# A change to a kernel

A Trainium2 kernel in Tile. Each change is traced through the code before it is run; then its result is given, and at the end why.

## The inputs

From the reference program:

~~~python
D_MODEL = 1024
BATCH = 1
SEQ = 1024
DEPTH = 1
CHUNK = 64
Q_BLOCK = 128
SB_HEADS = 8
SB_HEAD_DIM = 64
SB_WIDTH = SB_HEADS * SB_HEAD_DIM
HG_HEADS = 4
HG_HEAD_DIM = 128
HG_WIDTH = HG_HEADS * HG_HEAD_DIM
N_BRANCH = 2
D_FF = 4 * D_MODEL
IN_COLS = 3 * SB_WIDTH + 4 * HG_WIDTH + N_BRANCH * D_MODEL
EPS = 1e-6
kernel_name = "hybrid_stickbreak_hgrn2_gated_merge"
_drawn_inputs = setup_inputs
def setup_inputs(seed: int = 0) -> dict:
    key = jax.random.key(seed)
    ks = jax.random.split(key, 14)
    f32 = jnp.float32
    def nrm(k, shape, fan_in):
        return jax.random.normal(k, shape, f32) * (fan_in ** -0.5)
    return {
        "x": jax.random.normal(ks[0], (BATCH, SEQ, D_MODEL), f32),
        "norm1_g": 1.0 + 0.05 * jax.random.normal(ks[1], (DEPTH, D_MODEL), f32),
        "w_in": nrm(ks[2], (DEPTH, D_MODEL, IN_COLS), D_MODEL),
        "b_gate": 0.05 * jax.random.normal(ks[3], (DEPTH, N_BRANCH * D_MODEL), f32),
        "lb_logits": 0.5 * jax.random.normal(ks[4], (DEPTH + 1, HG_WIDTH), f32),
        "hg_norm_g": 1.0 + 0.05 * jax.random.normal(ks[5], (DEPTH, HG_WIDTH), f32),
        "w_o_sb": nrm(ks[6], (DEPTH, SB_WIDTH, D_MODEL), SB_WIDTH),
        "w_o_hg": nrm(ks[7], (DEPTH, HG_WIDTH, D_MODEL), HG_WIDTH),
        "w_out": nrm(ks[8], (DEPTH, D_MODEL, D_MODEL), D_MODEL),
        "norm2_g": 1.0 + 0.05 * jax.random.normal(ks[9], (DEPTH, D_MODEL), f32),
        "w_ff1": nrm(ks[10], (DEPTH, D_MODEL, D_FF), D_MODEL),
        "w_ff2": nrm(ks[11], (DEPTH, D_FF, D_MODEL), D_FF),
        "final_g": 1.0 + 0.05 * jax.random.normal(ks[12], (D_MODEL,), f32),
    }
def setup_inputs(seed=0):
    import zlib
    import numpy as np
    out = dict(_drawn_inputs(seed))
    spreads = {}
    factors = {'b_gate': 6.422, 'lb_logits': 2.921, 'hg_norm_g': 3.533}
    for name, (base, spread) in spreads.items():
        noise = np.random.default_rng([zlib.crc32(name.encode()), seed]).standard_normal(out[name].shape)
        drawn = base * np.exp(spread * noise) if base else spread * noise
        out[name] = __import__('jax').numpy.asarray(drawn.astype(out[name].dtype))
    for name, factor in factors.items():
        out[name] = (out[name] * factor).astype(out[name].dtype)
    return out
~~~

## The kernel

This version passes the check below. Parts that the changes do not touch are left out, as marked.

~~~python
from collections import deque
from contextlib import ExitStack
import concourse.bass as bass
import concourse.tile as tile
from concourse import mybir
from concourse._compat import with_exitstack
from concourse.masks import make_identity
F32 = mybir.dt.float32
F32R = mybir.dt.float32r
I32 = mybir.dt.int32
U8 = mybir.dt.uint8
AF = mybir.ActivationFunctionType
ALU = mybir.AluOpType
AX = mybir.AxisListType
PSUM = bass.MemoryType.PSUM
NOSYNC = mybir.DependencyInfo(mybir.DependencyClass.NoSync, mybir.DependencyReason.DATA)
P = 128
T = 1024
D = 1024
NT = T // P
KT = D // P
SBW = 512
HGW = 512
NHS = 8
DHS = 64
NHG = 4
FF = 4096
NG = FF // 512
EPS = 1e-6
C_Q, C_K, C_V = 0, 512, 1024
C_F, C_I, C_QH, C_GH = 1536, 2048, 2560, 3072
C_GA, C_GB = 3584, 4608
# ... lines 33 to 50 left out
):
    nc = tc.nc
    X = x[0]
    OUT = out[0]
    W_IN, W_OSB, W_OHG, W_OUT = w_in[0], w_o_sb[0], w_o_hg[0], w_out[0]
    W_F1, W_F2 = w_ff1[0], w_ff2[0]
    N_FULL, N_HALF = 40, 10
    AHEAD = 2
    cpool = ctx.enter_context(tc.tile_pool(name="consts", bufs=1))
    small = ctx.enter_context(tc.tile_pool(name="small", bufs=2))
    spool = ctx.enter_context(tc.tile_pool(name="slots", bufs=N_FULL))
    hpool = ctx.enter_context(tc.tile_pool(name="halves", bufs=N_HALF))
    wpool = ctx.enter_context(tc.tile_pool(name="wts", bufs=2))
    psum = ctx.enter_context(tc.tile_pool(name="psum", bufs=8, space=PSUM))
    def slot(name, dt=F32):
        return spool.tile([P, 1024], dt, tag="s", name=name)
    def slot_n(name, n, dt=F32):
        if n <= 512:
            return hpool.tile([P, 512], dt, tag="h", name=name)
        return slot(name, dt)
    def bank(name):
        return psum.tile([P, 512], F32, tag="p", name=name)
    class Lane:
        def __init__(self):
            self.ends = []
            self.last = None
            self.gates = ()
    lanes = {"main": Lane(), "fill": Lane()}
    cur = ["main"]
    def after(ins, earlier):
        if earlier is not None and earlier.ins is not ins.ins:
            tc.add_manual_dep(ins.ins, earlier.ins.name, NOSYNC, reason="issue order")
        return ins
    def open_block(name):
        cur[0] = name
        lane = lanes[name]
        lane.gates = (lane.last,)
        if name == "main":
            lane.ends.append(lane.last)
        else:
            ends = lanes["main"].ends
            lane.gates += tuple(ends[-AHEAD : len(ends) - AHEAD + 1])
    def pe(ins):
        lane = lanes[cur[0]]
        for g in lane.gates:
            after(ins, g)
        lane.last = ins
        return ins
    def matmul(*a, **k):
        return pe(nc.tensor.matmul(*a, **k))
    def transpose(dst, src):
        return pe(nc.tensor.transpose(dst, src, ident))
    last_load = [None]
    def load(dst, src):
        last_load[0] = after(nc.sync.dma_start(dst, src), last_load[0])
    hold = [None]
    def hi_copy(dst, src):
        after(nc.scalar.copy(dst, src), hold[0])
    def lo_sub(dst, src, hi):
        return nc.vector.tensor_tensor(out=dst, in0=src, in1=hi.bitcast(F32), op=ALU.subtract)
    def hi_lo(h, l, src):
        hi_copy(h, src)
        return lo_sub(l, src, h)
    def mul(out, a, b):
        nc.vector.tensor_tensor(out=out, in0=a, in1=b, op=ALU.mult)
    def halves():
        return ((i, slice(i * 512, (i + 1) * 512)) for i in range(2))
    ident = cpool.tile([P, P], F32, tag="ident", name="ident")
    make_identity(nc, ident)
    expo = cpool.tile([P, NT], F32, tag="expo", name="expo")
    nc.gpsimd.memset(expo, -0.5)
    xt = []
    def load_x(tb):
        xt.append(slot(f"x{tb}"))
        load(xt[tb], X[tb * P : (tb + 1) * P, :])
    for tb in range(2):
        load_x(tb)
    NPR = 44
    prow = slot_n("prow", P)[0:NPR, 0:P]
    r0 = 0
    for src, n in (
        (norm1_g[0], 8),
        (norm2_g[0], 8),
        (b_gate[0], 16),
        (lb_logits[0], 4),
        (lb_logits[1], 4),
        (hg_norm_g[0], 4),
    ):
        load(prow[r0 : r0 + n, :], src.rearrange("(a b) -> a b", b=P))
        r0 += n
    for tb in (2, 3):
        load_x(tb)
    pt = bank("ppar")
    pe(nc.tensor.transpose(pt[:, :NPR], prow, ident[:NPR, :NPR]))
    prm = cpool.tile([P, NPR], F32, tag="prm", name="prm")
    nc.vector.tensor_copy(prm, pt[:, :NPR])
    G1, G2, BG, LB0, LB1, HGN = 0, 8, 16, 32, 36, 40
    lb = cpool.tile([P, 4], F32, tag="lb", name="lb")
    oml = cpool.tile([P, 4], F32, tag="oml", name="oml")
    lmx = small.tile([P, 4], F32, tag="lmx", name="lmx")
    le = small.tile([P, 8], F32, tag="le", name="le")
    def lower_bounds():
        nc.vector.tensor_tensor(
            out=lmx, in0=prm[:, LB0 : LB0 + 4], in1=prm[:, LB1 : LB1 + 4], op=ALU.max
        )
        for j in range(2):
            nc.vector.tensor_tensor(
                out=le[:, 4 * j : 4 * j + 4],
                in0=prm[:, LB0 + 4 * j : LB0 + 4 * j + 4],
                in1=lmx,
                op=ALU.subtract,
            )
        nc.scalar.activation(le, le, AF.Exp)
        nc.vector.tensor_tensor(out=lmx, in0=le[:, 0:4], in1=le[:, 4:8], op=ALU.add)
        nc.vector.reciprocal(lmx, lmx)
        mul(lb, le[:, 0:4], lmx)
        nc.vector.tensor_scalar(
            out=oml, in0=lb, scalar1=-1.0, scalar2=1.0, op0=ALU.mult, op1=ALU.add
        )
    def inv_rms(ssq, n, inv, name):
        y = small.tile([P, n], F32, tag=f"rs_y{n}", name=f"{name}_y", bufs=4)
        nc.gpsimd.tensor_scalar(
            out=ssq, in0=ssq, scalar1=inv, scalar2=EPS, op0=ALU.mult, op1=ALU.add
        )
        nc.gpsimd.tensor_tensor(out=y, in0=ssq, in1=expo[:, :n], op=ALU.pow)
        return y
    last_evac, last_sq = [None], [None]
    def token_rstd(src, name, scr):
        ssq = small.tile([P, 1], F32, tag="ssq1", name=f"{name}_ss", bufs=4)
        last_sq[0] = after(
            nc.scalar.activation(scr, src, AF.Square, accum_out=ssq), last_evac[0]
        )
        return inv_rms(ssq, 1, 1.0 / D, name)
    class Acts:
        def __init__(self, name):
            self.name = name
            self.t = {}
        def make(self, half, kp):
            self.t[half, kp] = (
                slot(f"{self.name}h{half}{kp}", F32R),
                slot(f"{self.name}l{half}{kp}", F32R),
            )
            return self.t[half, kp]
        def mov(self, kt, half):
            h, l = self.t[half, kt // 2]
            c = (kt % 2) * 512
            return h[:, c : c + 512], l[:, c : c + 512]
        def stat(self, kt, tb):
            h, l = self.t[tb // 4, kt // 2]
            c = (kt % 2) * 512 + (tb % 4) * P
            return h[:, c : c + P], l[:, c : c + P]
    def norm_transpose(acts, half, src, gain0, name, lane):
        for kp in range(KT // 2):
            hi, lo = acts.make(half, kp)
            for j, cs in halves():
                kt = 2 * kp + j
                pb = bank(f"{name}t{half}{kt}")
                open_block(lane)
                for b in range(4):
                    transpose(
                        pb[:, b * P : (b + 1) * P],
                        src[4 * half + b][:, kt * P : (kt + 1) * P],
                    )
                g = prm[:, gain0 + kt : gain0 + kt + 1]
                last_evac[0] = nc.scalar.activation(hi[:, cs], pb, AF.Identity, scale=g)
                nc.vector.scalar_tensor_tensor(
                    out=lo[:, cs],
                    in0=pb,
                    scalar=g,
                    in1=hi[:, cs].bitcast(F32),
                    op0=ALU.mult,
                    op1=ALU.subtract,
                )
                yield
    class Quads:
        def __init__(self):
            self.raw, self.hl, self.s1 = {}, {}, []
        @staticmethod
        def part(t, pr, n):
            return t.rearrange("p (k t) -> p k t", k=2)[:, :, pr * P : (pr + n) * P]
        def fill(self, pr, src, name):
            banks = []
            for kp in range(KT // 2):
                if pr == 0:
                    for q in range(2):
                        self.raw[q, kp] = slot(f"{name}q{q}{kp}")
                pb = bank(f"{name}t{pr}{kp}")
                open_block("fill")
                for q in range(2):
                    for j in range(2):
                        kt, b = 2 * kp + j, 2 * q + j
                        transpose(
                            pb[:, b * P : (b + 1) * P],
                            src[2 * pr + q][:, kt * P : (kt + 1) * P],
                        )
                banks.append(pb)
                self.leave(pr, 0, kp, pb)
                self.split(1 + kp // 2, kp % 2, self.raw[0, kp], pr, 1)
            for kp in range(KT // 2):
                self.leave(pr, 1, kp, banks[kp])
        def leave(self, pr, q, kp, pb):
            last_evac[0] = after(
                nc.scalar.copy(
                    self.part(self.raw[q, kp], pr, 1),
                    pb[:, q * 256 : (q + 1) * 256].rearrange("p (k t) -> p k t", k=2),
                ),
                last_evac[0],
            )
        def split(self, i, kp, src, pr=0, n=4):
            if (i, kp) not in self.hl:
                self.hl[i, kp] = tuple(slot(f"sq{n_}{i}{kp}", F32R) for n_ in "hl")
            h, l = (self.part(t, pr, n) for t in self.hl[i, kp])
            self.last_lo = hi_lo(h, l, self.part(src, pr, n))
        def sums(self, pr, n, first=True, then=True):
            r = self.raw
            def tt(out, a, b, op):
                after(
                    nc.vector.tensor_tensor(
                        out=self.part(out, pr, n),
                        in0=self.part(a, pr, n),
                        in1=self.part(b, pr, n),
                        op=op,
                    ),
                    self.last_lo,
                )
# ... lines 276 to 285 left out
        def sum_form(self, i):
            r = self.raw
            src = {
                6: (r[0, 0], r[0, 1]),
                5: self.s1,
                7: (r[1, 0], r[1, 1]),
                4: (r[1, 2], r[1, 3]),
                3: (r[0, 2], r[0, 3]),
            }[i]
            for kp in range(2):
                self.split(i, kp, src[kp])
        def form(self, i, k, c0=0, n=512):
            h, l = self.hl[i, k // 2]
            c = (k % 2) * 512 + c0
            return h[:, c : c + n], l[:, c : c + n]
    class Unit:
        def __init__(self, name, pieces, wide=False):
            self.name = name
            self.pieces = pieces
            self.wide = wide
            self.raw = None
            self.hl = None
        def load(self):
            if self.raw is not None:
                return
            self.raw = []
            for i, dmas in enumerate(self.pieces):
                r = wpool.tile([P, 1024], F32, tag="raw", name=f"{self.name}r{i}")
                for lo_c, n, src in dmas:
                    kt = src.shape[1]
                    dst = r.rearrange("p (k c) -> p k c", k=kt)
                    load(dst[:, :, lo_c : lo_c + n], src)
                self.raw.append(r)
        def split(self):
            if self.hl is not None:
                return
            self.load()
            self.hl = []
            for i, r in enumerate(self.raw):
                if self.wide:
                    h = slot(f"{self.name}h{i}", F32R)
                    l = slot(f"{self.name}l{i}", F32R)
                else:
                    h = wpool.tile([P, 1024], F32R, tag="whi", name=f"{self.name}h{i}")
                    l = wpool.tile([P, 1024], F32R, tag="wlo", name=f"{self.name}l{i}")
                hi_lo(h, l, r)
                self.hl.append((h, l))
    def cols_unit(name, parts):
        dmas, c = [], 0
        for mat, c0, n in parts:
            dmas.append((c, n, mat[:, c0 : c0 + n].rearrange("(k p) c -> p k c", p=P)))
            c += n
        return Unit(name, [dmas])
    class Stream:
        def __init__(self, eager=False):
            self.eager = eager
            self.jobs = []
            self.pos = 0
            self.gen = None
        def add(self, units, body):
            self.jobs.append((units, body))
            return len(self.jobs)
        def _start(self):
            units, body = self.jobs[self.pos]
            for u in units:
                u.split()
            if self.pos > 0 or self.eager:
                self.prefetch()
            self.gen = body()
        def prefetch(self):
            nxt = []
            for us, _ in self.jobs[self.pos + 1 :]:
                nxt += [u for u in us if u.hl is None]
                if len(nxt) >= 2:
                    break
            if nxt:
                nxt[0].split()
            if len(nxt) > 1:
                nxt[1].load()
        def step(self):
            if self.gen is None:
                if self.pos >= len(self.jobs):
                    return False
                self._start()
            open_block("fill")
            if next(self.gen, StopIteration) is StopIteration:
                self.gen = None
                self.pos += 1
            return True
        def advance(self, n, upto):
            for _ in range(n):
                if self.pos >= upto or not self.step():
                    return
        def finish(self, upto):
            while self.pos < upto:
                if not self.step():
                    return
    st = Stream()
    def three(ps, wh, wl, xh, xl, first, last, goes_on=False):
        matmul(ps, wh, xh, start=first, stop=False, skip_group_check=goes_on)
        matmul(ps, wh, xl, start=False, stop=False, skip_group_check=goes_on)
        matmul(ps, wl, xh, start=False, stop=last, skip_group_check=goes_on)
    def proj_half(ps, hl, mov, nk, half, wcol=lambda k: k * P):
        wh, wl = hl
        for kt in range(nk):
            c = wcol(kt)
            xh, xl = mov(kt, half)
            three(ps, wh[:, c : c + P], wl[:, c : c + P], xh, xl, kt == 0, kt == nk - 1)
            if kt % 2 == 1:
                yield
    def proj_jobs(group, acts):
        def body():
            for half in range(2):
                for name, unit, ep in group:
                    ps = bank(f"{name}_{half}")
                    yield from proj_half(ps, unit.hl[0], acts.mov, KT, half)
                    ep(ps, half)
        return st.add([u for _, u, _ in group], body)
    def token_steps(name, unit, acts, tbs, epilogue):
        for tb in tbs:
            ps = bank(f"{name}_{tb}")[:, 0:256]
            for kt in range(KT):
                sh, sl = acts.stat(kt, tb)
                wh, wl = unit.hl[kt // 4]
                cs = slice((kt % 4) * 256, (kt % 4 + 1) * 256)
                three(ps, sh, sl, wh[:, cs], wl[:, cs], kt == 0, kt == KT - 1)
                if kt == 3:
                    yield
            epilogue(ps, tb)
            yield
    def wide_unit(name, mat, c0):
        return Unit(
            name,
            [
                [
                    (
                        0,
                        256,
                        mat[k * 512 : (k + 1) * 512, c0 : c0 + 256].rearrange(
                            "(k p) c -> p k c", p=P
                        ),
                    )
                ]
                for k in range(2)
            ],
            wide=True,
        )
    xn = Acts("xn")
    def norm1_half(half):
        for b in range(4):
            t = xt[4 * half + b]
            r = token_rstd(t, f"n1_{half}{b}", slot(f"n1scr{half}{b}"))
            nc.vector.tensor_scalar(out=t, in0=t, scalar1=r, scalar2=None, op0=ALU.mult)
    vt, qk, osb = {}, {}, {}
    def v_epilogue(quad):
        def ep(ps, tb):
            if tb % 2 == 0:
                vt[quad, tb // 2] = slot(f"V{quad}_{tb // 2}", F32R)
            V = vt[quad, tb // 2].rearrange("p (t h s d) -> p t h s d", t=2, h=4, s=2)
            src = ps.rearrange("p (h d) -> p h d", h=4)
            hi_lo(V[:, tb % 2, :, 0, :], V[:, tb % 2, :, 1, :], src)
        return ep
    def v_stat(h, tb):
        c = ((tb % 2) * 4 + h % 4) * P
        return vt[h // 4, tb // 2][:, c : c + P]
    def qk_epilogue(h):
        def ep(ps, half):
            if half == 0:
                qk[h] = tuple(slot(f"{n}{h}", F32R) for n in ("QH", "QL", "KS"))
            QH, QL, KS = qk[h]
            cs = slice(half * 512, (half + 1) * 512)
            hi_copy(KS[0:64, cs], ps[64:128])
            hi_copy(QH[0:64, cs], ps[0:64])
            lo_sub(KS[64:128, cs], ps[64:128], KS[0:64, cs])
            lo_sub(QL[0:64, cs], ps[0:64], QH[0:64, cs])
            for Q in (QH, QL):
                nc.gpsimd.dma_start(Q[64:128, cs].bitcast(F32), Q[0:64, cs].bitcast(F32))
        return ep
    def v_unit(quad):
        return wide_unit(f"wv{quad}", W_IN, C_V + quad * 256)
    def v_job(quad):
        unit = v_unit(quad)
        return st.add(
            [unit], lambda: token_steps(f"pjv{quad}", unit, xn, range(NT), v_epilogue(quad))
        )
    def qk_item(h):
        u = cols_unit(f"wqk{h}", [(W_IN, C_Q + h * DHS, DHS), (W_IN, C_K + h * DHS, DHS)])
        return f"pjqk{h}", u, qk_epilogue(h)
    def first_job():
        name, u_qk, ep = qk_item(0)
        u_v = v_unit(0)
        def body():
            v_ep = v_epilogue(0)
            for half in range(2):
                ps = bank(f"{name}_{half}")
                yield from proj_half(ps, u_qk.hl[0], xn.mov, KT, half)
                ep(ps, half)
                if half == 0:
                    u_v.split()
                    yield
                    st.prefetch()
                yield from token_steps("pjv0", u_v, xn, range(4 * half, 4 * half + 4), v_ep)
        return st.add([u_qk, u_v], body)
    j_qk = {0: first_job()}
    for h in range(1, NHS):
        j_qk[h] = proj_jobs([qk_item(h)], xn)
        if h == 4:
            v_job(1)
    QB_ORDER = (7, 0, 6, 1, 5, 2, 4, 3)
    items = [(h, qb) for h in range(NHS) for qb in QB_ORDER]
    zs, wTt, seen = {}, {}, {}
    lastsel = [None]
    def scores(h, qb):
        open_block("main")
        nk = (qb + 1) * P
        QH, QL, KS = qk[h]
        bt, rm = slot_n(f"bt{h}_{qb}", nk), slot_n(f"rm{h}_{qb}", nk)
        for s0 in range(0, nk, 512):
            m = min(nk - s0, 512)
            n = max(m, 256)
            z = bank(f"z{h}_{qb}_{s0}")
            for i, Q in enumerate((QH, QL)):
                matmul(
# ... lines 509 to 513 left out
                )
            c0, e = int(s0 == 0), m - (s0 + m == nk)
            nc.scalar.activation(
                rm[:, s0 + c0 - 1 : s0 + m - 1], z[:, c0:m], AF.Sigmoid, scale=-0.125
            )
            nc.scalar.activation(bt[:, s0 : s0 + e], z[:, :e], AF.Sigmoid, scale=0.125)
        lastsel[0] = nc.gpsimd.memset(bt[:, nk - 1 : nk], 0.0)
        zs[h, qb] = (bt, rm)
    bits = cpool.tile([P, 1024], U8, tag="bits", name="bits")
    nc.gpsimd.memset(bits, 0)
    nc.vector.tensor_copy(bits[:, 1024 - P - 1 : 1023], ident)
    def weights(h, qb):
        nk = (qb + 1) * P
        bt, rm = zs[h, qb]
        rr = rm[:, : nk - 1][:, ::-1]
        nc.vector.tensor_tensor_scan(
            out=rr,
            data0=rr,
            data1=bits[:, 1024 - nk : 1023][:, ::-1],
            initial=0.0,
            op0=ALU.mult,
            op1=ALU.max,
        )
        mul(bt[:, : nk - 1], bt[:, : nk - 1], rm[:, : nk - 1])
    def turn(h, qb):
        open_block("main")
        bt, rm = zs.pop((h, qb))
        qc, par = qb // 2, qb % 2
# ... lines 542 to 552 left out
        tiles = wTt[h, qc]
        qs = slice(par * P, (par + 1) * P)
        if par == 0:
            for t in tiles[-1]:
                after(nc.gpsimd.memset(t[:, (nkb - 1) % 4, qs].bitcast(F32), 0.0), lastsel[0])
        for i, (th, tl) in enumerate(tiles):
            n = min(qb + 1 - 4 * i, 4)
            if n <= 0:
                continue
            pw = bank(f"pw{h}_{qb}_{i}")
            for kb in range(n):
                s0 = (4 * i + kb) * P
# ... lines 565 to 568 left out
        seen[h, qc] = seen.get((h, qc), 0) + 1
        return (h, qc) if seen[h, qc] == 2 else None
    def values(h, qc):
        open_block("main")
        tiles = wTt.pop((h, qc))
        nkb = 2 * qc + 2
        po = bank(f"po{h}_{qc}")[:, 0:256]
        for kb in range(nkb):
            for i in range(2):
# ... lines 578 to 597 left out
    def hg_slot(h, key, half):
        if half == 0:
            hg[h, key] = slot(f"{key}{h}")
        return hg[h, key][:, half * 512 : (half + 1) * 512]
    def f_epilogue(h):
        def ep(ps, half):
            pp, k = hg_slot(h, "pp", half), hg_slot(h, "k", half)
            nc.scalar.activation(k, ps, AF.Sigmoid, scale=-1.0)
            nc.scalar.activation(pp, ps, AF.Sigmoid)
            nc.vector.tensor_scalar(
                out=k, in0=k, scalar1=oml[:, h : h + 1], scalar2=None, op0=ALU.mult
            )
            nc.vector.tensor_scalar(
                out=pp,
                in0=pp,
                scalar1=oml[:, h : h + 1],
                scalar2=lb[:, h : h + 1],
                op0=ALU.mult,
                op1=ALU.add,
            )
        return ep
    def i_job(h):
        unit = wide_unit(f"wi{h}", W_IN, C_I + h * P)
        def ep(ps, tb):
            for j in range(2):
                if tb == 0:
                    hg[h + j, "v"] = slot(f"v{h + j}")
                nc.scalar.copy(hg[h + j, "v"][:, tb * P : (tb + 1) * P], ps[:, j * P : (j + 1) * P])
        return st.add([unit], lambda: token_steps(f"pji{h}", unit, xn, range(NT), ep))
    def silu_epilogue(h, key):
        def ep(ps, half):
            t = hg_slot(h, key, half)
            nc.scalar.activation(t, ps, AF.Sigmoid)
            mul(t, ps, t)
        return ep
# ... lines 633 to 660 left out
    def chunks(t):
        return t.rearrange("p (c t) -> p c t", t=P)
    def over_chunks(t):
        return t.unsqueeze(1).to_broadcast([P, 4, P])
    def hg_levels(h):
        dec, k, q = (hg[h, n] for n in ("pp", "k", "q"))
        sc = hg[h, "sc"] = slot(f"sc{h}")
        def scores_of(name):
            open_block("main")
            banks = []
            for half in range(2):
                S = bank(f"{name}_{half}")
                for c in range(4):
                    cs = slice((4 * half + c) * P, (4 * half + c + 1) * P)
                    matmul(S[:, c * P : (c + 1) * P], k[:, cs], q[:, cs], start=True, stop=True)
                banks.append(S)
            return banks
        banks = scores_of(f"sd{h}")
        for half, cs in halves():
            mul(q[:, cs], q[:, cs], dec[:, cs])
        for half, cs in halves():
            mul(chunks(sc[:, cs]), chunks(banks[half]), over_chunks(ident))
        yield
        for l in range(7):
            H = 1 << l
# ... lines 686 to 688 left out
            else:
                open_block("main")
                S = bank(f"sl{h}_{l}")
# ... lines 692 to 718 left out
    def hg_tail(h):
        dec, k, q, g, v, sc = (hg.pop((h, n)) for n in ("pp", "k", "q", "g", "v", "sc"))
        fc = small.tile([P, NT], F32, tag="fc", name=f"fc{h}")
# ... lines 722 to 724 left out
        for half in range(2):
# ... lines 726 to 733 left out
        for half in range(2):
# ... lines 735 to 756 left out
        for half in range(2):
            open_block("main")
            po = bank(f"pho{h}_{half}")
            ssq = small.tile([P, 4], F32, tag="ssq4", name=f"hss{h}_{half}")
            sq = small.tile([P, P], F32, tag="sq", name=f"hsq{h}_{half}", bufs=1)
# ... lines 762 to 775 left out
        for half, cs in halves():
# ... lines 777 to 791 left out
    class Split:
        def __init__(self, name):
            self.name = name
            self.t = {}
        def put(self, i, src):
            h, l = slot(f"{self.name}h{i}", F32R), slot(f"{self.name}l{i}", F32R)
            hi_lo(h, l, src)
            self.t[i] = (h, l)
        def mov(self, kt, half):
            h, l = self.t[kt]
            s = slice(half * 512, (half + 1) * 512)
            return h[:, s], l[:, s]
    a_sb, a_hg = Split("asb"), Split("ahg")
    mgs = Acts("ms")
    scratch = ctx.enter_context(
        tc.tile_pool(name="scratch", bufs=1, space=bass.MemoryType.DRAM)
    )
    def dram(name, shape):
        return scratch.tile(shape, F32, tag=name, name=name)
    def half(name, dt=F32):
        return hpool.tile([P, 512], dt, tag="h", name=name)
    def add(out, a, b):
        nc.vector.tensor_tensor(out=out, in0=a, in1=b, op=ALU.add)
    def sub(out, a, b):
        nc.vector.tensor_tensor(out=out, in0=a, in1=b, op=ALU.subtract)
# ... lines 817 to 820 left out
    def gate_bias(which, cb):
        return prm[:, BG + which * KT + cb : BG + which * KT + cb + 1]
    def gate_cols(which, cb):
        c0 = (C_GA, C_GB)[which] + cb * P
        return slice(c0, c0 + P)
    class RawUnit(Unit):
        def __init__(self, cb):
            dmas = [
                [(0, P, W_IN[:, gate_cols(w, cb)].rearrange("(k p) c -> p k c", p=P))]
                for w in range(2)
            ]
            super().__init__(f"wga{cb}", dmas)
        def split(self):
            if self.hl is not None:
                return
            self.load()
            ra, rb = self.raw
            h, l = (
                wpool.tile([P, 1024], F32R, tag=t, name=f"{self.name}{t}") for t in ("whi", "wlo")
            )
            hi_lo(h, l, ra)
            sub(rb, ra, rb)
            sub(rb[:, 512:], rb[:, 512:], rb[:, 0:512])
            self.hl = [(h, l)]
        def split_t(self):
            if len(self.hl) == 1:
                t = slot(f"{self.name}t", F32R)
                self.hl.append((t[:, 0:512], t[:, 512:]))
                hi_lo(*self.hl[1], self.raw[1][:, 512:])
# ... lines 850 to 852 left out
        def steps_of(ps, wt, w0, half_, k0, start):
            wh, wl = u.hl[wt]
            for k in range(4):
                c = (w0 + k) * P
                xh, xl = xn.mov(k0 + k, half_)
                three(
                    ps, wh[:, c : c + P], wl[:, c : c + P], xh, xl, start and k == 0, k == 3, True
                )
                if k % 2 == 1:
                    yield
# ... lines 863 to 880 left out
    def sum_forms():
        raw = {}
        def whole(i, j, kp):
            h, l = (t.bitcast(F32) for t in xn.t[i, 2 * j + kp])
            nc.gpsimd.dma_start(l, h, accum_op=ALU.add)
            raw[i, j, kp] = l
        def split(m, kp, src):
            forms[m, kp] = tuple(slot(f"gs{n}{m}{kp}", F32R) for n in "hl")
            hi_lo(*forms[m, kp], src)
# ... lines 890 to 894 left out
        for kp in range(2):
# ... lines 896 to 902 left out
        for kp in range(2):
            split(5, kp, s1[kp])
            yield
        for kp in range(2):
# ... lines 907 to 913 left out
        for kp in range(2):
# ... lines 915 to 923 left out
        src = W_OSB[:, cp * 256 : (cp + 1) * 256].rearrange("(k p) c -> p k c", p=P)
# ... lines 925 to 949 left out
    class GatePair:
        def __init__(self, cb):
            self.cb = cb
        def load(self):
            cb = self.cb
            self.raw = [
                wpool.tile([P, 1024], F32, tag="raw", name=f"wg{cb}r{i}") for i in range(2)
            ]
            for i, s_, which in ((0, 0, 0), (0, 1, 1), (1, 1, 1)):
                load(
                    self.raw[i][:, s_ * 512 : (s_ + 1) * 512].rearrange("p (k c) -> p k c", k=4),
                    W_IN[i * 512 : (i + 1) * 512, gate_cols(which, cb)].rearrange(
                        "(k p) c -> p k c", p=P
                    ),
                )
            self.wo = half(f"wor{cb}")
            load(
                self.wo.rearrange("p (k c) -> p k c", k=4),
                W_OHG[:, cb * P : (cb + 1) * P].rearrange("(k p) c -> p k c", p=P),
            )
        def load_sums(self):
            cb = self.cb
            self.p, self.y = slot(f"pr{cb}"), slot(f"yr{cb}")
            for t, d in ((self.p, pd), (self.y, yd)):
                load(t.rearrange("p (k t) -> p k t", k=2), d[cb])
        def split(self):
            cb = self.cb
            r0, r1 = self.raw
            s0, s1 = slice(0, 512), slice(512, 1024)
            sub(r0[:, s0], r0[:, s1], r0[:, s0])
            sub(r1[:, s0], r1[:, s1], r0[:, s0])
            h, l = (
                wpool.tile([P, 1024], F32R, tag=t, name=f"{t}g{cb}") for t in ("whi", "wlo")
            )
            hi_lo(h, l, r1)
            self.w = {6: (h[:, s0], l[:, s0]), 3: (h[:, s1], l[:, s1])}
            sub(r0[:, s1], r1[:, s1], r0[:, s1])
            h, l = (slot(f"tg{n}{cb}", F32R) for n in "hl")
            hi_lo(h, l, r0)
            self.w.update({5: (h[:, s0], l[:, s0]), 7: (h[:, s1], l[:, s1])})
            h, l = (half(f"wo{n}{cb}", F32R) for n in "hl")
            hi_lo(h, l, self.wo)
            self.hg = h, l
        def product(self, i, ps, start):
            open_block("fill")
            wh, wl = self.w[i]
            for k in range(4):
                c = k % 2 * 512
                xh, xl = (t[:, c : c + 512] for t in forms[i, k // 2])
                ws = slice(k * P, (k + 1) * P)
                three(ps, wh[:, ws], wl[:, ws], xh, xl, start and k == 0, k == 3, True)
        def hg_product(self, i):
            open_block("fill")
            ps = bank(f"pyh{self.cb}_{i}")
            for _ in proj_half(ps, self.hg, a_hg.mov, 4, i):
                pass
            return ps
        def gate(self, t, which):
            nc.scalar.activation(t, t, AF.Sigmoid, bias=gate_bias(which, self.cb))
        def x6(self):
            self.X = bank(f"gX{self.cb}")
            self.product(6, self.X, True)
            self.u2 = half(f"gu{self.cb}")
            add(self.u2, self.p[:, 0:512], self.X)
        def y5(self):
            self.Y = bank(f"gY{self.cb}")
            self.product(5, self.Y, True)
        def x7(self):
            self.product(7, self.X, False)
            p1, p14 = self.p[:, 0:512], self.p[:, 512:1024]
            add(p1, p1, self.X)
            add(p1, p1, self.Y)
            add(p14, p14, self.X)
            self.gate(p1, 1)
            self.gate(p14, 0)
        def late_half(self):
            ps = self.hg_product(1)
            p1, p14, y = self.p[:, 0:512], self.p[:, 512:1024], self.y[:, 512:1024]
            mul(y, y, p14)
            mul(p1, p1, ps)
            add(y, y, p1)
            self.out(1, y)
        def y3(self):
            self.product(3, self.Y, False)
            add(self.u2, self.u2, self.Y)
            self.gate(self.u2, 1)
        def early_half(self):
            ps = self.hg_product(0)
            y = self.y[:, 0:512]
            mul(self.u2, self.u2, ps)
            add(y, y, self.u2)
            self.out(0, y)
        def out(self, i, y):
            kp, j = self.cb // 2, self.cb % 2
            if i == 1 and kp < 3:
                nc.sync.dma_start(md[kp][:, j, :], y)
                return
            if (i, kp) not in mgs.t:
                mgs.make(i, kp)
            h, l = (t[:, j * 512 : (j + 1) * 512] for t in mgs.t[i, kp])
            hi_lo(h, l, y)
    def late_merged(kp):
        r = slot(f"mr{kp}")
        load(r.rearrange("p (k t) -> p k t", k=2), md[kp])
        hi_lo(*mgs.make(1, kp), r)
# ... lines 1055 to 1078 left out
    def norm2_token(tb):
        hsrc[tb] = slot(f"hn{tb}")
        r = token_rstd(hres[tb], f"n2_{tb}", hsrc[tb])
        yield
        nc.vector.scalar_tensor_tensor(
            out=hsrc[tb], in0=hres[tb], scalar=r, in1=g2b[0], op0=ALU.mult, op1=ALU.mult
        )
        hd[tb] = dram(f"hd{tb}", [P, D])
        nc.sync.dma_start(hd[tb], hres[tb])
    def wout_job(n):
        cs = slice(n * 512, (n + 1) * 512)
# ... lines 1090 to 1117 left out
    AHEAD_AT = (2, 4, 6)
    for n in range(2):
        j_wout = wout_job(n)
    NPAIR, NCH = FF // 256, FF // 512
    ad = [dram(f"ad{c}", [P, 7, 2, 512]) for c in range(NCH)]
    def relu_square(dst, src):
        nc.scalar.activation(dst, src, AF.Relu)
        nc.scalar.activation(dst, dst, AF.Square)
    class UpPair:
        def __init__(self, j):
            self.j = j
        def load(self):
            self.raw = []
            for i in range(2):
                if self.j in (1, 2):
                    r = slot(f"w1_{self.j}r{i}")
                else:
                    r = wpool.tile([P, 1024], F32, tag="raw", name=f"w1_{self.j}r{i}")
                r = r.rearrange("p (k c) -> p k c", k=4)
                src = W_F1[i * 512 : (i + 1) * 512, self.j * 256 : (self.j + 1) * 256]
                load(r, src.rearrange("(k p) c -> p k c", p=P))
                self.raw.append(r)
        def split(self):
            j = self.j
            r0, r1 = self.raw
            c_h, c_l = (
                half(f"b11{n}{j}", F32R).rearrange("p (k c) -> p k c", k=4) for n in "hl"
            )
            hi_lo(c_h, c_l, r0[:, :, 0:P])
            d_h, d_l = (
                wpool.tile([P, 1024], F32R, tag=t, name=f"{t}u{j}").rearrange(
                    "p (k c) -> p k c", k=4
                )
                for t in ("whi", "wlo")
            )
            hi_lo(d_h, d_l, r1)
            self.w = {
                1: (c_h, c_l),
                2: (d_h[:, :, 0:P], d_l[:, :, 0:P]),
                3: (d_h[:, :, P:], d_l[:, :, P:]),
            }
        def sums(self):
            r0, r1 = self.raw
            b11, b12, b21, b22 = (r[:, :, c : c + P] for r in (r0, r1) for c in (0, P))
            sub(b11, b12, b11)
            sub(b12, b22, b12)
            sub(b22, b22, b11)
            sub(b21, b21, b22)
        def sum_hi(self, i):
            h, l = (
                slot(f"t{i}{n}{self.j}", F32R).rearrange("p (k c) -> p k c", k=4) for n in "hl"
            )
            for m, c in ((5, 0), (7, P)) if i == 0 else ((4, 0), (6, P)):
                self.w[m] = (h[:, :, c : c + P], l[:, :, c : c + P])
            self.t = h, l
            return nc.scalar.copy(h, self.raw[i])
        def sum_lo(self, i):
            h, l = self.t
            return lo_sub(l, self.raw[i], h)
        def sum_split(self, i):
            self.sum_hi(i)
            self.sum_lo(i)
        def product(self, i, ps, start, stop=False, c0=0, n=512, ks=range(4)):
            open_block("fill")
            wh, wl = self.w[i]
            for k in ks:
                xh, xl = hn.form(i, k, c0, n)
                three(
                    ps[:, c0 : c0 + n], wh[:, k], wl[:, k], xh, xl, start and k == 0, k == 3, True
                )
        def put(self, m, t, n=1):
            dst = ad[self.j // 2][:, m - 1 : m - 1 + n, self.j % 2, :]
            nc.sync.dma_start(dst, t.rearrange("p (m t) -> p m t", m=n))
        def w1(self, c0=0, n=512):
            if c0 == 0:
                self.W = bank(f"pW{self.j}")
                self.p1 = half(f"p1_{self.j}")
            self.product(1, self.W, True, False, c0, n)
            last_evac[0] = nc.scalar.copy(self.p1[:, c0 : c0 + n], self.W[:, c0 : c0 + n])
        def w2(self, c0=0, n=512, ks=range(4)):
            self.product(2, self.W, False, True, c0, n, ks)
            if c0 + n == 512:
                self.a11 = half(f"a11_{self.j}")
                relu_square(self.a11, self.W)
                self.put(3, self.a11)
        def x6(self):
            self.X = bank(f"pX{self.j}")
            self.product(6, self.X, True)
            self.u2 = half(f"u2_{self.j}")
            add(self.u2, self.p1, self.X)
        def y5(self):
            self.Y = bank(f"pY{self.j}")
            self.product(5, self.Y, True)
        def x7(self):
            self.product(7, self.X, False)
            self.a22 = half(f"a22_{self.j}")
            add(self.a22, self.p1, self.X)
            add(self.a22, self.a22, self.Y)
            relu_square(self.a22, self.a22)
            self.put(4, self.a22)
        def x4(self):
            self.product(4, self.X, False, True)
            add(self.p1, self.p1, self.X)
            self.s12 = slot(f"s12_{self.j}")
            add(self.s12[:, 0:512], self.a11, self.a22)
            relu_square(self.p1, self.p1)
        def x4_end(self):
            add(self.s12[:, 512:1024], self.p1, self.a22)
            self.put(1, self.s12, 2)
            sub(self.p1, self.p1, self.a11)
            self.put(6, self.p1)
        def y3(self):
            self.product(3, self.Y, False, True)
            add(self.u2, self.u2, self.Y)
            relu_square(self.u2, self.u2)
        def y3_end(self):
            s5 = half(f"s5_{self.j}")
            add(s5, self.a11, self.u2)
            self.put(5, s5)
            sub(self.u2, self.u2, self.a22)
            self.put(7, self.u2)
    pairs = [UpPair(j) for j in range(NPAIR)]
    def prepare(j):
        if j < NPAIR:
            u = pairs[j]
            u.load()
            u.split()
            u.sums()
            u.sum_split(1)
            u.sum_split(0)
# ... lines 1248 to 1283 left out
    GROUPS = (
        ((4, "21", "11", -1), (7, "21", "22", 1)),
        ((3, "12", "22", -1), (5, "22", None, 0)),
        ((1, "11", "22", 1), (2, "11", None, 0)),
        ((6, "11", "12", 1),),
    )
    LANDS = {
# ... lines 1291 to 1297 left out
    }
    gfb = [None]
    fin = {}
    def half_ssq(tb, n):
        ssq = small.tile([P, 1], F32, tag=f"fss{n}", name=f"fss{tb}_{n}", bufs=8)
        scr = half(f"fsc{tb}_{n}")
        nc.scalar.activation(
            scr, hres[tb][:, n * 512 : (n + 1) * 512], AF.Square, accum_out=ssq
        )
        fin[tb, n] = ssq
        if n == 0:
            nc.gpsimd.tensor_scalar(
                out=ssq, in0=ssq, scalar1=1.0 / D, scalar2=EPS, op0=ALU.mult, op1=ALU.add
            )
        else:
            nc.gpsimd.tensor_scalar(
                out=ssq, in0=ssq, scalar1=1.0 / D, scalar2=fin[tb, 0], op0=ALU.mult, op1=ALU.add
            )
    def finish_tokens(tb):
        r = small.tile([P, 1], F32, tag="rs_y1", name=f"fr{tb}", bufs=4)
        nc.gpsimd.tensor_tensor(out=r, in0=fin[tb, 1], in1=expo[:, 0:1], op=ALU.pow)
        y = slot(f"y{tb}")
        for n, cs in halves():
            if tb % 2 == 1 and n == 0:
                nc.scalar.mul(y[:, cs], hres[tb][:, cs], r)
            else:
                nc.vector.scalar_tensor_tensor(
                    out=y[:, cs], in0=hres[tb][:, cs], scalar=r, in1=gfb[0][:, cs],
# ... lines 1326 to 1328 left out
    def two_rows(t):
        return t.rearrange("p (k c) -> p k c", k=2)
    steps = [(gi, c) for gi in range(len(GROUPS)) for c in range(NCH)]
    NST = len(steps)
    din, ops, pmb = {}, {}, {}
    def down_load(i):
# ... lines 1335 to 1337 left out
        s_, raw = {}, {}
        for m, b0, b1, _ in GROUPS[gi]:
            for q in (b0, b1):
                if q is None or q in raw:
                    continue
                if not raw:
                    t = wpool.tile([P, 1024], F32, tag="raw", name=f"w2_{i}{q}")
                else:
                    t = slot(f"w2_{i}{q}")
                raw[q] = two_rows(t)
# ... lines 1348 to 1355 left out
    def down_split(i):
# ... lines 1357 to 1359 left out
        s_, raw = din.pop(i)
        ops[i] = []
        for n_, (m, b0, b1, sign) in enumerate(GROUPS[gi]):
            tag = f"{m}_{c}"
            src = raw[b0]
            if b1 is not None:
                src = raw["12" if m == 3 else b1]
                (add if sign > 0 else sub)(src, raw[b0], raw[b1])
            if n_ == 0 and i < NST - 1:
                th, tl = (
                    two_rows(wpool.tile([P, 1024], F32R, tag=n, name=f"{n}d{tag}"))
                    for n in ("whi", "wlo")
                )
            else:
                th, tl = (two_rows(slot(f"t{n}{tag}", F32R)) for n in "hl")
            hi_lo(th, tl, src)
# ... lines 1376 to 1378 left out
    def down_products(c, tb, m, sh, sl, th, tl):
        open_block("fill")
        if c == 0:
            pmb[m, tb] = bank(f"pm{m}_{tb}")
        ts_ = slice(tb * P, (tb + 1) * P)
        for k in range(2):
            three(
                pmb[m, tb], sh[:, k, ts_], sl[:, k, ts_], th[:, k], tl[:, k],
                c == 0 and k == 0, c == NCH - 1 and k == 1,
            )
    def land(m, tb):
        for q, sign in LANDS[m]:
            h = hres[2 * tb + int(q[0]) - 1]
            cs = slice((int(q[1]) - 1) * 512, int(q[1]) * 512)
            (add if sign > 0 else sub)(h[:, cs], h[:, cs], pmb[m, tb])
    def mlp_down():
        for i, (gi, c) in enumerate(steps):
# ... lines 1396 to 1400 left out
            if not last or c < NCH - 2:
                for o in ops[i]:
                    for tb in range(4):
                        down_products(c, tb, *o)
                        if c == NCH - 1:
                            land(o[0], tb)
            else:
                for tb in range(4):
                    for b in (1, 0):
# ... lines 1410 to 1412 left out
                    if tb:
                        finish_tokens(2 * tb - 1)
                finish_tokens(NT - 1)
            if i < NT - 1:
                for tb in (0, 1) if i == 0 else (i + 1,):
                    hres[tb] = slot(f"hb{tb}")
                    load(hres[tb], hd[tb])
            if gi == 1 and c == 0:
                gfb[0] = slot("gf")
                load(gfb[0], final_g.partition_broadcast(P))
            if last and c < 4:
                half_ssq(2 * c, 0)
                half_ssq(2 * c, 1)
                finish_tokens(2 * c)
                half_ssq(2 * c + 1, 0)
                mul(hres[2 * c + 1][:, 0:512], hres[2 * c + 1][:, 0:512], gfb[0][:, 0:512])
    u_qk0, u_v0 = st.jobs[0][0]
    norm1_half(0)
    u_qk0.load()
    u_v0.load()
    for tb in range(4, NT):
        load_x(tb)
    hold[0] = last_sq[0]
    u_qk0.split()
    hold[0] = None
    for _ in norm_transpose(xn, 0, xt, G1, "xn", "main"):
        pass
    st.advance(5, 1)
    norm1_half(1)
    lower_bounds()
    st.advance(8, 1)
    for _ in norm_transpose(xn, 1, xt, G1, "xn", "main"):
        pass
    st.finish(j_qk[0])
    n_fill = 9 * (j_hg[0] - j_qk[0]) + 16
    ready = deque()
    done = 0
    scores(*items[0])
    weights(*items[0])
    scores(*items[1])
    for i, it in enumerate(items):
        if i + 1 < len(items):
            weights(*items[i + 1])
        if i + 2 < len(items):
            st.finish(j_qk[items[min(i + 4, len(items) - 1)][0]])
            scores(*items[i + 2])
        want = (i + 1) * n_fill // len(items)
        st.advance(want - done, j_hg[1])
        done = want
        r = turn(*it)
# ... lines 1463 to 1468 left out
    make_masks()
    st.finish(j_hg[0])
    FILL = (3, 3, 3, 3, 3)
    owed = 0.0
    for h in range(NHG + 1):
        lev = hg_levels(h) if h < NHG else iter(())
        tail = hg_tail(h - 1) if h > 0 else iter(())
        upto = (j_hg[2], j_hg[3], j_raw[5], j_sb[1], j_sb[3])[h]
        going = True
        while going:
            going = False
            for g in (lev, tail):
                if next(g, StopIteration) is not StopIteration:
                    going = True
                    owed += FILL[h]
                    st.advance(int(owed), upto)
                    owed -= int(owed)
        if h + 1 < NHG:
            st.finish(j_hg[h + 1])
        if h > 1:
            a_hg.put(h - 2, ohg[h - 2])
    a_hg.put(NHG - 1, ohg[NHG - 1])
    st.finish(j_sb[3])
    gates()
    first = pairs[:2]
    st2.finish(j_wout - 2)
    st2.advance(7, j_wout - 1)
    first[0].load()
    first[0].split()
    first[0].sums()
    st2.finish(j_wout - 1)
    first[1].load()
    g2b[0] = slot("g2b")
    load(g2b[0], norm2_g[0].partition_broadcast(P))
    for tb in range(NT):
        st2.advance(1, j_wout)
        if tb == 1:
            first[1].split()
            first[1].sums()
        if tb == NT - 1:
            first[0].w1(0, 256)
        side = norm2_token(tb)
        next(side)
        if tb == NT - 1:
            hn.sums(2, 1, then=False)
        if tb in (4, 5, 6):
# ... lines 1515 to 1517 left out
        for _ in side:
            pass
        if tb == 6:
            hn.sums(1, 1)
# ... lines 1522 to 1549 left out
    hn.sum_form(4)
    pairs[2].split()
    pairs[2].sums()
    hn.sum_form(3)
    mlp_up()
    mlp_down()
_INS = [
# ... lines 1557 to 1559 left out
_OUTS = [((1, 1024, 1024), "float32")]
def kernel(**inputs):
    import numpy as _np
    import concourse.bacc as _bacc
    import concourse.tile as _tile
    from concourse import mybir as _mybir
    from concourse.bass_utils import run_bass_kernel_spmd as _run
    nc = _bacc.Bacc("TRN2", target_bir_lowering=False, num_devices=1)
    arrays, args = {}, []
    for name in _INS:
        a = _np.ascontiguousarray(inputs[name])
        arrays[f"in_{name}_dram"] = a
        args.append(
            nc.dram_tensor(
# ... lines 1574 to 1576 left out
    for i, (shape, dtype) in enumerate(_OUTS):
        dt = _mybir.dt.from_np(_np.dtype(dtype))
        args.append(nc.dram_tensor(f"out_{i}_dram", shape, dt, kind="ExternalOutput").ap())
# ... lines 1580 to 1585 left out
~~~

## The check

Each version is built for the chip and then run in the instruction-level simulator with its race detector on. The run must end, and the outputs must be finite and agree with the reference within bounds. A version can fail by a data race, a semaphore race, a deadlock, NaN or inf, wrong values, a read of memory that it has not written, or a refusal by the build. The simulator fills memory that was never written with NaN and refuses most reads of bytes that still belong to an earlier tile. Tile gives a tile its slot at its first write; tiles of one tag take their slots in the order in which the code first writes them, while other ready work may be reordered; a deadlock over slots is found when the kernel is built.

## Change 1, to the kernel above

~~~diff
--- before.py
+++ after.py
@@ -123,8 +123,6 @@
     def load_x(tb):
         xt.append(slot(f"x{tb}"))
         load(xt[tb], X[tb * P : (tb + 1) * P, :])
-    for tb in range(2):
-        load_x(tb)
     NPR = 44
     prow = slot_n("prow", P)[0:NPR, 0:P]
     r0 = 0
@@ -136,10 +134,8 @@
         (lb_logits[1], 4),
         (hg_norm_g[0], 4),
     ):
-        load(prow[r0 : r0 + n, :], src.rearrange("(a b) -> a b", b=P))
+        nc.scalar.dma_start(prow[r0 : r0 + n, :], src.rearrange("(a b) -> a b", b=P))
         r0 += n
-    for tb in (2, 3):
-        load_x(tb)
     pt = bank("ppar")
     pe(nc.tensor.transpose(pt[:, :NPR], prow, ident[:NPR, :NPR]))
     prm = cpool.tile([P, NPR], F32, tag="prm", name="prm")
@@ -199,17 +195,18 @@
             h, l = self.t[tb // 4, kt // 2]
             c = (kt % 2) * 512 + (tb % 4) * P
             return h[:, c : c + P], l[:, c : c + P]
-    def norm_transpose(acts, half, src, gain0, name, lane):
+    def norm_transpose(acts, half, src, gain0, name, lane, b0=0, n=4):
         for kp in range(KT // 2):
-            hi, lo = acts.make(half, kp)
-            for j, cs in halves():
+            hi, lo = acts.t[half, kp] if b0 else acts.make(half, kp)
+            for j in range(2):
+                cs = slice(j * 512 + b0 * P, j * 512 + (b0 + n) * P)
                 kt = 2 * kp + j
-                pb = bank(f"{name}t{half}{kt}")
+                pb = bank(f"{name}t{half}{kt}_{b0}")[:, 0 : n * P]
                 open_block(lane)
-                for b in range(4):
+                for b in range(n):
                     transpose(
                         pb[:, b * P : (b + 1) * P],
-                        src[4 * half + b][:, kt * P : (kt + 1) * P],
+                        src[4 * half + b0 + b][:, kt * P : (kt + 1) * P],
                     )
                 g = prm[:, gain0 + kt : gain0 + kt + 1]
                 last_evac[0] = nc.scalar.activation(hi[:, cs], pb, AF.Identity, scale=g)
@@ -385,11 +382,11 @@
         matmul(ps, wh, xh, start=first, stop=False, skip_group_check=goes_on)
         matmul(ps, wh, xl, start=False, stop=False, skip_group_check=goes_on)
         matmul(ps, wl, xh, start=False, stop=last, skip_group_check=goes_on)
-    def proj_half(ps, hl, mov, nk, half, wcol=lambda k: k * P):
+    def proj_half(ps, hl, mov, nk, half, wcol=lambda k: k * P, ts=slice(0, 512)):
         wh, wl = hl
         for kt in range(nk):
             c = wcol(kt)
-            xh, xl = mov(kt, half)
+            xh, xl = (t[:, ts] for t in mov(kt, half))
             three(ps, wh[:, c : c + P], wl[:, c : c + P], xh, xl, kt == 0, kt == nk - 1)
             if kt % 2 == 1:
                 yield
@@ -431,10 +428,10 @@
             wide=True,
         )
     xn = Acts("xn")
-    def norm1_half(half):
-        for b in range(4):
-            t = xt[4 * half + b]
-            r = token_rstd(t, f"n1_{half}{b}", slot(f"n1scr{half}{b}"))
+    def norm1(tbs):
+        for tb in tbs:
+            t = xt[tb]
+            r = token_rstd(t, f"n1_{tb}", slot(f"n1scr{tb}"))
             nc.vector.tensor_scalar(out=t, in0=t, scalar1=r, scalar2=None, op0=ALU.mult)
     vt, qk, osb = {}, {}, {}
     def v_epilogue(quad):
@@ -478,7 +475,8 @@
             v_ep = v_epilogue(0)
             for half in range(2):
                 ps = bank(f"{name}_{half}")
-                yield from proj_half(ps, u_qk.hl[0], xn.mov, KT, half)
+                for ts in (slice(0, 256), slice(256, 512)) if half == 0 else (slice(0, 512),):
+                    yield from proj_half(ps[:, ts], u_qk.hl[0], xn.mov, KT, half, ts=ts)
                 ep(ps, half)
                 if half == 0:
                     u_v.split()
@@ -1427,18 +1425,26 @@
                 half_ssq(2 * c + 1, 0)
                 mul(hres[2 * c + 1][:, 0:512], hres[2 * c + 1][:, 0:512], gfb[0][:, 0:512])
     u_qk0, u_v0 = st.jobs[0][0]
-    norm1_half(0)
+    for tb in (0, 1):
+        load_x(tb)
     u_qk0.load()
+    for tb in (2, 3):
+        load_x(tb)
     u_v0.load()
     for tb in range(4, NT):
         load_x(tb)
+    norm1((0, 1))
     hold[0] = last_sq[0]
     u_qk0.split()
     hold[0] = None
-    for _ in norm_transpose(xn, 0, xt, G1, "xn", "main"):
+    for _ in norm_transpose(xn, 0, xt, G1, "xn", "main", 0, 2):
+        pass
+    norm1((2, 3))
+    st.advance(4, 1)
+    for _ in norm_transpose(xn, 0, xt, G1, "xn", "main", 2, 2):
         pass
     st.advance(5, 1)
-    norm1_half(1)
+    norm1(range(4, NT))
     lower_bounds()
     st.advance(8, 1)
     for _ in norm_transpose(xn, 1, xt, G1, "xn", "main"):
~~~

### Trace

1. The diff, hunk by hunk.
 - The early `load_x` calls for tokens 0 to 3 are removed. They touch tag "s" (pool `slots`, 40 buffers) and the `load` chain.
 - The parameter loads into `prow` (tag "h") move from `load` to `nc.scalar.dma_start`.
 - `norm_transpose` gains `b0, n`: a bank slice `0 : n * P`, column slice `cs`, and reuse of `acts.t[half, kp]`.
 - `proj_half` gains `ts`, which slices the moving operand.
 - `norm1_half(half)` becomes `norm1(tbs)`, with `n1scr{tb}` in tag "s".
 - `first_job` runs half 0 as two 256-column groups in one bank.
 - The driver reorders the x loads, `u_qk0.load()`, `u_v0.load()` (tag "raw", `wpool`, 2 buffers), `norm1`, the `hold` window, the transposes and `st.advance(4, 1)`.

2. Parameter loads. There are six scalar-queue DMAs to disjoint rows of `prow`: 8+8+16+4+4+4 = 44 = `NPR`. The read is `nc.tensor.transpose(pt[:, :NPR], prow, ident[:NPR, :NPR])`. These DMAs leave the `after` chain, but that chain is only a NoSync issue order; Tile derives the wait from the tile accesses. The Trainium skill's DMA page lists ACT as a legal HWDGE issuer, and nothing is cast. This closes.

3. `norm_transpose` with (0, 2), then (2, 2). For `b0` = 0, `cs` is 0:256 for j = 0 and 512:768 for j = 1. For `b0` = 2 it is 256:512 and 768:1024. Together they cover 0:1024 of `hi` and `lo`. The sources are `src[0], src[1]`, then `src[2], src[3]`. `b0` = 0 calls `make`, and the second call finds `acts.t[0, kp]`. With the defaults (0, 4) the slices are those of the old code. Correct indices.

4. Is the second `start=True` in one bank harmful? `proj_half(ps[:, ts], ...)` opens columns 0:256 and finishes kt = 0..7, then opens 256:512. `first_mm` clears the bits of the whole bank, not its data, and the first group takes no further matmul after that. The order holds: kt = 7 yields, the next `step` calls `open_block("fill")`, and its matmuls are gated on `lane.last`, the stop matmul of the first group. No partial sum is lost.

5. Step counts. `advance(4, 1)` runs kt pairs (0,1), (2,3), (4,5), (6,7) on columns 0:256, which read only what the first transposes wrote. `advance(5, 1)` runs four more steps on 256:512 and a fifth for `ep(ps, half)`, ending at the bare `yield`. `advance(8, 1)` then runs the prefetch and 4 x 2 token steps on tokens 0..3. No step reads half 1 of `xn` early.

6. PSUM. `ps` of `pjqk0_0` is first written before the eight banks of the second transposes and holds one of 8 buffers until `ep`. The other seven turn over through the evacuations, which need nothing from `ps`. No cycle there.

7. Tag "raw", bufs=2. `u_qk0` comes from `cols_unit`: one piece, one tile `wqk0r0`. `u_v0` comes from `wide_unit`: `for k in range(2)`, two tiles `wv0r0` and `wv0r1`. By first write the order is:
 - `wqk0r0` takes buffer 1;
 - `wv0r0` takes buffer 2;
 - `wv0r1` needs a release.

 Which release can come first? `wv0r0` is read by `u_v0.split()`, which is called in `_start` under `advance(4, 1)`. `wqk0r0` is read by `u_qk0.split()`, that is `hi_copy` and `lo_sub`. So `wv0r1` waits at least for the split of `wqk0r0`.

8. What does that split wait for? `hold[0] = last_sq[0]` stands just before `u_qk0.split()`, and `hi_copy` does `after(nc.scalar.copy(dst, src), hold[0])`. At that point `last_sq[0]` is the `AF.Square` of token 1, from `norm1((0, 1))`. It writes `scr`, the tile `n1scr1`, tag "s". So the copy out of `wqk0r0` cannot be scheduled before the first write of `n1scr1`.

9. Order of first writes in tag "s", new code: `x0`, `x1`, `x2`, `x3`, then `x4`..`x7` from `for tb in range(4, NT): load_x(tb)`, and only then `n1scr0`, `n1scr1`, because `norm1((0, 1))` stands after that loop. Tiles of one tag are first written in code order, so `n1scr0` must follow the load of `x7`. The count is no obstacle (10 tiles of 40); the order is.

10. What does the load of `x7` wait for? `load` chains each DMA: `last_load[0] = after(nc.sync.dma_start(dst, src), last_load[0])`. The new chain is x0, x1, `wqk0r0`, x2, x3, `wv0r0`, `wv0r1`, x4, x5, x6, x7. So `x4`..`x7` cannot be issued before the load of `wv0r1`.

11. Do steps 7 to 10 close a ring? They do:
 - the load of `wv0r1` needs the release of `wqk0r0`;
 - that release needs `hi_copy` of `u_qk0`;
 - `hi_copy` follows the Square of token 1, which writes `n1scr1`;
 - `n1scr1` follows `x4`..`x7` in tag "s";
 - `x4` follows the load of `wv0r1` in the chain.

 Every edge comes from a printed line or the stated slot rule.

12. Can anything break it? A third "raw" buffer does not exist. The other holder, `wv0r0`, is released only after `u_v0.split()` reads it. Its `hi_copy` runs with `hold[0]` None, and its `wide` outputs are slots of tag "s" (`wv0h0`, `wv0l0`), which come in code order after `n1scr1` and so after `x7`: the same ring again.

13. Does the old code show the same ring? There `norm1_half(0)` stood before `u_qk0.load()`, so tag "s" ran x0..x3, `n1scr00`..`n1scr03`, then x4..x7. The squares of tokens 0..3 needed only x0..x3, which came before the weights in the chain. `hi_copy` could run, `wqk0r0` was released, `wv0r1` loaded, and x4 followed. The move of `norm1((0, 1))` below the x4..x7 loads is what closes the ring.

14. Remaining places. `lower_bounds()` and `norm1(range(4, NT))` keep their relative place. `xt` is still appended in order 0..7. Left-out bodies (`raw_job`, `sb_job` and others) come after this point in the program and cannot loosen the ring.

15. Weighing. Operands, indices, accumulation flags and step counts hold. The ring over "raw" and "s" is certain under in-order first writes and is met while the kernel is scheduled, before any value is computed. The forecast is a deadlock over slots, found by the build.

Verdict before the run: it deadlocks (chance of passing: 4 in 100).

### Result

The version deadlocked.

~~~text
DeadlockException: Deadlock detected!
Tile wv0r1_149 (needed by I-150, InstDMACopy from kernel.py::105) is waiting for a slot of tag 'raw' of pool 'wts' (bufs=2); all of that tag's slots are held by wqk0r0_140, wv0r0_147.
If the tiles on a line above must be live at the same time, raise bufs= for their tag or give some of them another tag.
  line 1586, in kernel: with _tile.TileContext(nc) as tc:
~~~

## Trying a fix

Steps 7 to 11 found this ring: `wv0r1_149` needs one of the two 'raw' slots held by `wqk0r0_140` and `wv0r0_147`. The fault is placing `norm1((0, 1))` after the `x4`..`x7` loop; moving it ahead lets `n1scr1` precede `x4`.

~~~diff
--- before.py
+++ after.py
@@ -1432,7 +1432,7 @@
         load_x(tb)
     u_v0.load()
+    norm1((0, 1))
     for tb in range(4, NT):
         load_x(tb)
-    norm1((0, 1))
     hold[0] = last_sq[0]
     u_qk0.split()
~~~

Tag "s" now runs `x0`..`x3`, `n1scr0`, `n1scr1`, `x4`..`x7`. The squares need only `x0` and `x1`, so the copy and subtraction free `wqk0r0`, `wv0r1` loads and `x4` follows. No tile is added. The remaining risk is a fault in the newly split transposes or in the two groups of one bank, which the build failure hid; the indices and accumulation order make that unlikely. Chance of passing: 88 in 100.

The patched version passed the check.

The run confirms that scheduling completes and the check passes with the squares of tokens 0 and 1 ahead of `x4`; it was not run on a chip. The patch cures the fault for the check by moving one line. It gives up no hunk of the change: the place of `u_v0.load()`, the scalar-queue loads and the split transposes stay. Those hunks were run only together.

## Why change 1 failed

The deciding rule stands with the check: tiles of one tag are first written in code order. Before the change, `norm1_half(0)` stood ahead of both weight loads and of the `x4` to `x7` loads. The squares that `hi_copy` had to follow therefore had their scratch tiles placed before any load that comes after `wv0r1` in the chain.

On a chip. The build stops while the instructions are being ordered, so no program exists and nothing reaches a chip.

The trace in hindsight. Steps 9 to 11 decided it: the tag order, the load chain, then the ring, which the message bears out on its `raw` side. Step 9's ten tiles of tag "s", eight of `x` and two of scratch, show that the order and not the capacity of that tag was the obstacle.

Step 14 set the left-out bodies aside; the ring needed none of them.

To carry over. When the order of chained loads and compute changes, list each tag's first writes in the new code order and check that no release needed by a chained load depends on a tile whose first write follows, in its own tag, that of a tile which a later load of that chain fills.
